# A change to a kernel

A Trainium2 kernel in Tile. Each change is traced through the code before it is run; then its result is given, and at the end why.

## The inputs

From the reference program:

~~~python
D_MODEL = 1024
BATCH = 1
SEQ = 2048
DEPTH = 1
CHUNK = 64
RWKV_HEADS = 16
RWKV_HEAD_DIM = 64
RWKV_WIDTH = RWKV_HEADS * RWKV_HEAD_DIM
DECAY_LORA = 64
ICLR_LORA = 64
S5_GROUPS = 32
S5_GROUP_DIM = 16
S5_WIDTH = S5_GROUPS * S5_GROUP_DIM
S5_STATE = 64
SHIFT_WIDTH = 3 * RWKV_WIDTH + DECAY_LORA + ICLR_LORA
IN_WIDTH = SHIFT_WIDTH + RWKV_WIDTH + 2 * S5_WIDTH + 2 * D_MODEL
SPLIT_POINTS = (SHIFT_WIDTH,
                SHIFT_WIDTH + RWKV_WIDTH,
                SHIFT_WIDTH + RWKV_WIDTH + S5_WIDTH,
                SHIFT_WIDTH + RWKV_WIDTH + 2 * S5_WIDTH,
                SHIFT_WIDTH + RWKV_WIDTH + 2 * S5_WIDTH + D_MODEL)
RWKV_SPLITS = (RWKV_WIDTH, 2 * RWKV_WIDTH, 3 * RWKV_WIDTH, 3 * RWKV_WIDTH + DECAY_LORA)
RMS_EPS = 1e-6
LNX_EPS = 64e-5
DT_MIN = 1e-3
DT_MAX = 1e-1
kernel_name = 'rwkv7_s5_gated_hybrid_block'
_first_inputs = setup_inputs
_narrow_inputs = setup_inputs
~~~

The reference program's inputs, by name, type and shape:

~~~text
x: float32 [1, 2048, 1024]
norm_g: float32 [1, 1024]
w_in: float32 [1, 1024, 7296]
mu_shift: float32 [1, 3200]
w0: float32 [1, 1024]
w_up: float32 [1, 64, 1024]
a0: float32 [1, 1024]
a_up: float32 [1, 64, 1024]
k_k: float32 [1, 1024]
k_a: float32 [1, 1024]
r_k: float32 [1, 16, 64]
lnx_g: float32 [1, 1024]
lnx_b: float32 [1, 1024]
lam_re: float32 [1, 32, 64]
lam_im: float32 [1, 32, 64]
log_dt: float32 [1, 32]
b_re: float32 [1, 32, 64, 16]
b_im: float32 [1, 32, 64, 16]
c_re: float32 [1, 32, 16, 64]
c_im: float32 [1, 32, 16, 64]
d_skip: float32 [1, 32, 16]
w_glu: float32 [1, 512, 1024]
b_glu: float32 [1, 1024]
p_a: float32 [1, 1024, 1024]
p_b: float32 [1, 512, 1024]
w_out: float32 [1, 1024, 1024]
final_g: float32 [1024]
~~~

## The kernel

This version passes the check below. Parts that the changes do not touch are left out, as marked.

~~~python
import math
from contextlib import ExitStack
import concourse.bass as bass
import concourse.tile as tile
from concourse import mybir
from concourse._compat import with_exitstack
from concourse.masks import make_identity
F32 = mybir.dt.float32
F32R = mybir.dt.float32r
AF = mybir.ActivationFunctionType
ALU = mybir.AluOpType
PSUM = bass.MemoryType.PSUM
DRAM = bass.MemoryType.DRAM
P = 128
T = 2048
D = 1024
NP = 8
TB = 512
NTB = T // TB
C = 64
NC = TB // C
G = 32
GB = 8
SC = 8
# ... lines 25 to 33 stand in the diff
@with_exitstack
def tile_rwkv7_s5_block(
    ctx: ExitStack,
    tc: tile.TileContext,
    x: bass.AP,
    norm_g: bass.AP,
    w_in: bass.AP,
# ... lines 41 to 65 left out
):
    nc = tc.nc
    pe, dve, act, pool, sp = nc.tensor, nc.vector, nc.scalar, nc.gpsimd, nc.sync
# ... lines 69 to 72 left out
    wp = ctx.enter_context(tc.tile_pool(name="wp", bufs=2))
    psg = ctx.enter_context(tc.tile_pool(name="psg", bufs=2, space=PSUM))
    psm = ctx.enter_context(tc.tile_pool(name="psm", bufs=3, space=PSUM))
# ... lines 76 to 87 left out
    def ctile(name, shape, dt=F32):
        return const.tile(shape, dt, tag=name, name=name)
# ... lines 90 to 92 left out
    ones = wp.tile([P, 4, P], F32, tag="raw", name="ones")[:, 0, :]
# ... lines 94 to 97 left out
    amask = ctile("amask", [P, 2, C])
# ... lines 99 to 109 left out
    mhalf = ctile("mhalf", [P, 1])
# ... lines 111 to 113 left out
    prows = wp.tile([P, 4, P], F32, tag="raw", name="prows")[0:93, 0, :]
    o = 0
    for src, n in ((mu_shift, 25), (w0, 8), (a0, 8), (k_k, 8), (k_a, 8), (r_k, 8), (lnx_g, 8), (lnx_b, 8), (d_skip, 4), (b_glu, 8)):
# ... lines 117 to 119 left out
        sp.dma_start(out=prows[o:o + n, :], in_=s.rearrange("(n p) -> n p", p=P))
        o += n
    pps = psm.tile([P, 512], F32, tag="m", name="pps")
    pe.transpose(pps[:, 0:93], prows, ident[0:93, 0:93])
    prm = ctile("prm", [P, 93])
    dve.tensor_copy(prm, pps[:, 0:93])
    pd = ctile("pd", [P, 25 + 8 * 4 + 8])
    dve.tensor_scalar(out=pd[:, 0:25], in0=prm[:, 0:25], scalar1=-1.0, scalar2=1.0, op0=ALU.mult, op1=ALU.add)
# ... lines 128 to 133 stand in the diff
    def omm(i):
        return pd[:, i:i + 1]
# ... lines 136 to 151 stand in the diff
            hi, lo = w[k // 4]
            pe.matmul(ps, hi[:, k % 4, :], xhi[:, k, :], start=(k == 0), stop=False)
            pe.matmul(ps, hi[:, k % 4, :], xlo[:, k, :], start=False, stop=False)
            pe.matmul(ps, lo[:, k % 4, :], xhi[:, k, :], start=False, stop=(k == nk - 1))
            if k % n == n - 1:
                yield 3 * n
    def gemm(ps, w, xs, nk):
        for _ in gemm_g(ps, w, xs, nk):
            pass
    def split(hi, lo, src, scale=None):
        if scale is None:
            act.copy(hi, src)
            dve.tensor_tensor(out=lo, in0=src, in1=hi.bitcast(F32), op=ALU.subtract)
        else:
            act.activation(out=hi, in_=src, func=AF.Copy, scale=scale)
            dve.scalar_tensor_tensor(out=lo, in0=src, scalar=scale, in1=hi.bitcast(F32), op0=ALU.mult, op1=ALU.subtract)
    with ExitStack() as ph1:
        one = ph1.enter_context(tc.tile_pool(name="one", bufs=1))
        up = ph1.enter_context(tc.tile_pool(name="up", bufs=2))
        u1 = ph1.enter_context(tc.tile_pool(name="u1", bufs=1))
        zp = ph1.enter_context(tc.tile_pool(name="zp", bufs=3))
        sm = ph1.enter_context(tc.tile_pool(name="sm", bufs=3))
        hp = ph1.enter_context(tc.tile_pool(name="hp", bufs=2))
        pst = ph1.enter_context(tc.tile_pool(name="pst", bufs=2, space=PSUM))
        pso = ph1.enter_context(tc.tile_pool(name="pso", bufs=1, space=PSUM))
        drx = ph1.enter_context(tc.tile_pool(name="drx", bufs=2, space=DRAM))
        carry = one.tile([P, 25], F32, tag="carry", name="carry")
        pool.memset(carry, 0.0)
# ... lines 180 to 210 stand in the diff
                    act.activation(out=junk, in_=xf, func=AF.Square, accum_out=ss[:, q:q + 1])
                dve.tensor_tensor(out=ss[:, 0:1], in0=ss[:, 0:1], in1=ss[:, 1:2], op=ALU.add)
                dve.tensor_scalar(out=ss[:, 0:1], in0=ss[:, 0:1], scalar1=1.0 / D, scalar2=1e-6, op0=ALU.mult, op1=ALU.add)
# ... lines 214 to 241 stand in the diff
                        for k in range(4):
                            kk_ = 4 * a + k
                            pe.matmul(ps, hi[:, k, :], xhi[:, kk_, :], start=(kk_ == 0), stop=False)
                            pe.matmul(ps, hi[:, k, :], xlo[:, kk_, :], start=False, stop=False)
                            pe.matmul(ps, lo[:, k, :], xhi[:, kk_, :], start=False, stop=(kk_ == 7))
# ... lines 247 to 261 stand in the diff
                shift(ps, zl, 24)
                act.activation(out=zl[0:64], in_=zl[0:64], func=AF.Tanh)
                XW[tb] = hp.tile([P, TB], F32R, tag="xw", name=f"xw{tb}")
                XA[tb] = hp.tile([P, TB], F32R, tag="xa", name=f"xa{tb}")
                act.copy(XW[tb][0:64], zl[0:64])
                act.copy(XA[tb][64:128], zl[64:128])
                dve.tensor_tensor(out=XW[tb][64:128], in0=zl[0:64], in1=XW[tb][0:64].bitcast(F32), op=ALU.subtract)
                dve.tensor_tensor(out=XA[tb][0:64], in0=zl[64:128], in1=XA[tb][64:128].bitcast(F32), op=ALU.subtract)
            return [Job(w_in[:, 3072:3200], tbs, f"lora{tbs[0]}", fin)]
        def rkv(p, tbs):
            jobs = []
            for i, key in enumerate(("r", "k", "v")):
                def fin(tb, ps, i=i, key=key):
                    dst = zp.tile([P, TB], F32, tag=key, name=f"z{key}{tb}_{p}")
                    shift(ps, dst, i * 8 + p)
                    Z[p, tb, key] = dst
                jobs.append(Job(w_in[:, i * D + p * P:i * D + (p + 1) * P], tbs, f"{key}{p}{tbs[0]}", fin))
            return jobs
        base = {"u": 4224, "ga": 3200, "gb": 4736, "ma": 5248, "mb": 6272}
        def extra(kind, i, tbs):
            c0 = base[kind] + i * P
            def fin(tb, ps):
                nm = f"{kind}{i}_{tb}"
                t = u1.tile([P, TB], F32, tag="sq", bufs=2, name="ex" + nm)
# ... lines 286 to 291 stand in the diff
                    pool.dma_start(out=us_d[i][:, :, tb * 64:(tb + 1) * 64], in_=t.rearrange("p (s c) -> p s c", s=SC))
                else:
                    act.activation(out=t, in_=ps, func=AF.Tanh, scale=0.5)
                    dst = sa_d if kind == "ma" else sb_d
# ... lines 296 to 301 stand in the diff
            for i, src in enumerate((w_up, a_up)):
                for j in range(2):
                    sp.dma_start(out=lraw[64 * j:64 * j + 64, i, :], in_=src[0, :, p * P:(p + 1) * P])
            lhi = wp.tile([P, 2, P], F32R, tag="lhi", bufs=1, name="lhi" + n)
            llo = wp.tile([P, P], F32R, tag="llo", bufs=1, name="llo" + n)
            act.copy(lhi, lraw)
            for j in range(2):
                dve.tensor_tensor(out=llo[HS[j]], in0=lraw[HS[j], j, :], in1=lhi[HS[j], j, :].bitcast(F32), op=ALU.subtract)
            LW[p, half] = (lhi, llo)
        def prep1(p, tb):
            n = f"_{p}_{tb}"
            r, k, v = Z[p, tb, "r"], Z[p, tb, "k"], Z.pop((p, tb, "v"))
            xw, xa = XW[tb], XA[tb]
            u = U[p, tb] = dict(v=v)
            lhi, llo = LW[p, tb // 2]
            psi = psm.tile([P, TB], F32, tag="m", name="psi" + n)
            pe.matmul(psi, lhi[:, 1, :], xa, start=True, stop=False)
# ... lines 319 to 362 stand in the diff
            u = U[p, tb]
            po = u["po"]
            y = u1.tile([P, TB], F32, tag="y", name="y" + n)
            act.copy(y, po)
            u["y"] = y
        def post1b(p, tb):
            n = f"_{p}_{tb}"
            u = U[p, tb]
            sq = u1.tile([P, TB], F32, tag="ysq", name="ysq" + n)
            act.activation(out=sq, in_=u["y"], func=AF.Square)
# ... lines 373 to 418 stand in the diff
            y = u["y"]
            dve.scalar_tensor_tensor(out=y, in0=y, scalar=col(65, p), in1=u["rs"], op0=ALU.mult, op1=ALU.mult)
# ... lines 421 to 431 stand in the diff
                pas = [psm.tile([P, 4, 2 * C], F32, tag="m", name=f"A{n}_{c2}_{h}") for h in range(2)]
                for i in range(4):
                    c = 4 * c2 + i
                    for h in range(2):
# ... lines 436 to 442 stand in the diff
                            s0 = 64 * h + 32 * b
                            sp.dma_start(out=ld[h, b].rearrange("c s t -> s c t"), in_=at[s0:s0 + 32, :, h, 32 * b:32 * b + 32])
                yield
            ix = u1.tile([P, 32, 32], F32, tag="IX", name="IX" + n)
            ldf = ld.rearrange("h b c s t -> (h b c) s t")
            for q in range(4):
                sp.dma_start(out=ix[32 * q:32 * q + 32], in_=ldf)
            bt = up.tile([P, NC, 2, C], F32, tag="BT", name="BT" + n)
# ... lines 451 to 456 left out
            su = up.tile([P, NC, P], F32, tag="SU", name="SU" + n)
            u.update(su=su, at=at, bt=bt)
            pv = psm.tile([P, NC, C], F32, tag="m", name="pv" + n)
            for c in range(NC):
                for h in range(2):
                    pe.matmul(pv[HS[1 - h], c, :], v[HS[h], c * C:(c + 1) * C], cen[HS[h], HS[h]], start=True, stop=True)
            act.copy(su[64:128, :, 0:64], pv[64:128])
            act.copy(su[0:64, :, 64:128], pv[0:64])
# ... lines 465 to 483 stand in the diff
            for q in range(4):
                sp.dma_start(out=rdf[:, :, q, :], in_=rf[32 * q:32 * q + 32])
            r64 = up.tile([P, NC, C], F32, tag="R64", name="R64" + n)
            for h in range(2):
                for b in range(2):
                    s0 = 64 * h + 32 * b
                    sp.dma_start(out=r64[s0:s0 + 32, :, 32 * b:32 * b + 32], in_=rd[h, b].rearrange("c a q t -> (a q) c t"))
                pool.memset(r64[64 * h + 32:64 * h + 64, :, 0:32], 0.0)
# ... lines 492 to 501 stand in the diff
                    s0 = 64 * h
                    pe.matmul(pz[s0 + 32:s0 + 64, 32 * c:32 * c + 32], at[s0:s0 + 32, c, h, 32:64], t11[s0:s0 + 32, c, :], start=True, stop=True)
# ... lines 504 to 509 stand in the diff
            for c in range(NC):
                for h in range(2):
                    s0 = 64 * h
                    pe.matmul(pr[s0:s0 + 32, 32 * c:32 * c + 32], zt[s0 + 32:s0 + 64, c, :], r64[s0 + 32:s0 + 64, c, 32:64], start=True, stop=True)
            for h in range(2):
                s0 = 64 * h
                act.copy(r64[s0:s0 + 32, :, 32:64], pr[s0:s0 + 32, 0:256].rearrange("p (c t) -> p c t", t=32))
            yield
# ... lines 518 to 524 stand in the diff
                cur = su[:, c, :]
# ... lines 526 to 545 stand in the diff
                    pe.matmul(pn[HS[h], 0:C], bt[:, c, h, :], cur[:, HS[h]], start=True, stop=True)
                for h in range(2):
                    if c + 1 < NC:
                        nxt = su[HS[h], c + 1, HS[h]]
                    elif tb % 2 == 0:
                        nxt = U[p, tb + 1]["su"][HS[h], 0, HS[h]]
                    else:
                        nxt = ust[HS[h], p, :]
                    dve.scalar_tensor_tensor(out=nxt, in0=pn[HS[h], 0:C], scalar=dec[HS[h]], in1=us[HS[h]], op0=ALU.mult, op1=ALU.add)
                for h in range(2):
                    pe.matmul(oc[HS[h]], cur[:, HS[h]], at[:, c, h, C:2 * C], start=False, stop=True)
                yield
        units = [(p, tb) for half in range(2) for p in range(NP) for tb in (2 * half, 2 * half + 1)]
        NU = len(units)
# ... lines 560 to 570 stand in the diff
        it = iter(exs)
        def take(n, tbs):
            return [extra(*next(it), tbs) for _ in range(n)]
        pro = lora(h0) + rkv(0, h0)
        pro2 = take(6, h0) + rkv(1, h0)
        for q, ne in zip(range(2, 8), (3, 4, 4, 4, 4, 3)):
# ... lines 577 to 657 stand in the diff
        sw = ph2.enter_context(tc.tile_pool(name="s5w", bufs=1))
        s2 = ph2.enter_context(tc.tile_pool(name="s5x", bufs=2))
        ya = ph2.enter_context(tc.tile_pool(name="ya", bufs=1))
        psx = ph2.enter_context(tc.tile_pool(name="psx", bufs=1, space=PSUM))
        psy = ph2.enter_context(tc.tile_pool(name="psy", bufs=2, space=PSUM))
        drs = ph2.enter_context(tc.tile_pool(name="drs", bufs=1, space=DRAM))
        def tt(o_, a, b, op, e=None):
            (e or dve).tensor_tensor(out=o_, in0=a, in1=b, op=op)
        MU, AD, SU = ALU.mult, ALU.add, ALU.subtract
        def st(name, shape=None):
            return one.tile(shape or [P, G], F32, tag=name, name=name)
# ... lines 669 to 677 left out
        sp.dma_start(out=dt, in_=log_dt[0].partition_broadcast(P))
# ... lines 679 to 727 left out
        for _ in range(2):
            tt(rho, rho, rho, MU)
        er, ei = st("er"), st("ei")
        for _ in range(3):
# ... lines 732 to 750 left out
        for i, s in enumerate((c_re, c_im)):
            cr = s2.tile([P, 4, C], F32, tag="cload", name=f"cl{i}")
            sp.dma_start(out=cr, in_=s[0].rearrange("(a g) h p -> (g h) a p", a=4))
            for a in range(4):
                ps = psm.tile([P, 512], F32, tag="m", name=f"cps{i}_{a}")
                pe.transpose(ps[0:64, 0:P], cr[:, a, :], ident)
                src = ps[0:64, 0:P].rearrange("p (g h) -> p g h", h=16)
# ... lines 758 to 878 left out
        def stage_a(tb):
            hi = ya.tile([P, 8, TB], F32R, tag="yhi", name=f"yhi{tb}")
            lo = ya.tile([P, 8, TB], F32R, tag="ylo", name=f"ylo{tb}")
            for q in range(4):
                raw = s2.tile([P, 8, P], F32, tag="yraw", name=f"yraw{tb}_{q}")
# ... lines 884 to 886 left out
            for m in range(8):
# ... lines 888 to 890 left out
                sg = s2.tile([P, TB], F32, tag="sg", name=f"sg{m}_{tb}")
# ... lines 892 to 897 left out
    with ExitStack() as ph3:
        wo = ph3.enter_context(tc.tile_pool(name="wo", bufs=1))
        e2 = ph3.enter_context(tc.tile_pool(name="e2", bufs=2))
        e1 = ph3.enter_context(tc.tile_pool(name="e1", bufs=1))
        pso = ph3.enter_context(tc.tile_pool(name="psout", bufs=1, space=PSUM))
        fgb = wo.tile([P, D], F32, tag="fgb", name="fgb")
        sp.dma_start(out=fgb, in_=final_g.partition_broadcast(P))
        whi = wo.tile([P, 8, D], F32R, tag="wohi", name="wohi")
        wlo = wo.tile([P, 8, D], F32R, tag="wolo", name="wolo")
        for k in range(8):
            raw = e2.tile([P, 8, P], F32, tag="xres", name=f"woraw{k}")
# ... lines 909 to 911 left out
        for tb in range(NTB):
            hi = e1.tile([P, 4, TB], F32R, tag="yshi", name=f"yshi{tb}")
            lo = e1.tile([P, 4, TB], F32R, tag="yslo", name=f"yslo{tb}")
            for k in range(4):
                raw = e2.tile([P, TB], F32, tag="sgb", name=f"ysraw{tb}_{k}")
# ... lines 917 to 971 left out
def kernel(**inputs):
# ... lines 973 to 979 left out
    for name in _INS:
        a = _np.ascontiguousarray(inputs[name])
        arrays[f"in_{name}_dram"] = a
        args.append(nc.dram_tensor(f"in_{name}_dram", a.shape, _mybir.dt.from_np(a.dtype), kind="ExternalInput").ap())
    for i, (shape, dtype) in enumerate(_OUTS):
        dt = _mybir.dt.from_np(_np.dtype(dtype))
        args.append(nc.dram_tensor(f"out_{i}_dram", shape, dt, kind="ExternalOutput").ap())
# ... lines 987 to 991 left out
~~~

## The check

Each version is built for the chip and then run in the instruction-level simulator with its race detector on. The run must end, and the outputs must be finite and agree with the reference within bounds. A version can fail by a data race, a semaphore race, a deadlock, NaN or inf, wrong values, a read of memory that it has not written, or a refusal by the build. The simulator fills memory that was never written with NaN and refuses most reads of bytes that still belong to an earlier tile. Tile gives a tile its slot at its first write; tiles of one tag take their slots in the order in which the code first writes them, while other ready work may be reordered; a deadlock over slots is found when the kernel is built.

## Change 1, to the kernel above

~~~diff
--- before.py
+++ after.py
@@ -25,9 +25,9 @@
 NCH = T // SC
 EH = math.exp(-0.5)
 MAGIC = 12582912.0
-MANUAL = {mybir.EngineType.PE}
 RATE = 6.75
-SKIP = (6, 7, 15, 16, 17)
+SKIP = ()
+SOLVE = 4
 C1 = 6.28125
 C2 = 0.0019350051879882812
 C3 = 2.0 * math.pi - C1 - C2
@@ -128,6 +128,9 @@
     dve.tensor_scalar(out=pd[:, 25:41], in0=prm[:, 25:41], scalar1=0.5, scalar2=None, op0=ALU.mult)
     dve.tensor_scalar(out=pd[:, 41:49], in0=prm[:, 49:57], scalar1=0.5, scalar2=None, op0=ALU.mult)
     dve.tensor_scalar(out=pd[:, 49:57], in0=prm[:, 49:57], scalar1=-0.5, scalar2=1.0, op0=ALU.mult, op1=ALU.add)
+    pd2 = ctile("pd2", [P, 57])
+    dve.tensor_scalar(out=pd2[:, 41:49], in0=prm[:, 41:49], scalar1=0.5, scalar2=None, op0=ALU.mult)
+    dve.tensor_scalar(out=pd2[:, 49:57], in0=prm[:, 41:49], scalar1=-1.0, scalar2=None, op0=ALU.mult)
     dve.tensor_scalar(out=pd[:, 57:65], in0=prm[:, 85:93], scalar1=0.5, scalar2=None, op0=ALU.mult)
     def mu(i):
         return prm[:, i:i + 1]
@@ -136,16 +139,20 @@
     def col(base, i, tl=None):
         tl = prm if tl is None else tl
         return tl[:, base + i:base + i + 1]
-    def load_w(src, nk, name):
-        parts = []
+    def dma_w(src, nk, name):
+        raws = []
         for a in range(0, nk, 4):
             raw = wp.tile([P, 4, P], F32, tag="raw", name=f"raw_{name}_{a}")
             pool.dma_start(out=raw, in_=src[a * P:(a + 4) * P, :].rearrange("(k p) c -> p k c", p=P))
-            hi = wp.tile([P, 4, P], F32R, tag="whi", bufs=3, name=f"whi_{name}_{a}")
-            lo = wp.tile([P, 4, P], F32R, tag="wlo", bufs=3, name=f"wlo_{name}_{a}")
-            split(hi, lo, raw)
-            parts.append((hi, lo))
-        return parts
+            raws.append(raw)
+        return raws
+    def split_w(raw, name):
+        hi = wp.tile([P, 4, P], F32R, tag="whi", bufs=3, name=f"whi_{name}")
+        lo = wp.tile([P, 4, P], F32R, tag="wlo", bufs=3, name=f"wlo_{name}")
+        split(hi, lo, raw)
+        return hi, lo
+    def load_w(src, nk, name):
+        return [split_w(raw, f"{name}_{i}") for i, raw in enumerate(dma_w(src, nk, name))]
     def gemm_g(ps, w, xs, nk, n=2):
         xhi, xlo = xs
         for k in range(nk):
@@ -180,31 +187,30 @@
         ust = one.tile([P, NP, C], F32, tag="ust", name="ust")
         pool.memset(ust, 0.0)
         HS = (slice(0, 64), slice(64, 128))
-        selr = one.tile([P, 4, 32], F32, tag="selr", name="selr")
+        selr = one.tile([P, 32], F32, tag="selr", name="selr")
         pool.memset(selr, 0.0)
-        for q in range(3):
-            for h in range(2):
-                pool.memset(selr[HS[h], q, 2 * q + h:2 * q + h + 1], 1.0)
-        scv = one.tile([P, 2], F32, tag="scv", name="scv")
-        pool.memset(scv[0:64, 0:1], 1.0)
-        pool.memset(scv[64:128, 0:1], 1.0 / 64)
-        pool.memset(scv[0:64, 1:2], 0.0)
-        pool.memset(scv[64:128, 1:2], 64e-5)
+        for h in range(2):
+            pool.memset(selr[HS[h], h:h + 1], 1.0)
+        onec = one.tile([P, 1], F32, tag="onec", name="onec")
+        pool.memset(onec, 1.0)
         def c3(t):
             return t.rearrange("p (c t) -> p c t", t=C)
         H, XW, XA, Z, GT, U = {}, {}, {}, {}, {}, {}
         ngb = one.tile([P, D], F32, tag="ngb", name="ngb")
         sp.dma_start(out=ngb, in_=norm_g[0].partition_broadcast(P))
-        def phase_a(tb):
+        def phase_a(tb, early):
             hhi = hp.tile([P, 8, TB], F32R, tag="hhi", name=f"hhi{tb}")
             hlo = hp.tile([P, 8, TB], F32R, tag="hlo", name=f"hlo{tb}")
             H[tb] = (hhi, hlo)
-            for j in range(TB // P):
+            def front(j):
                 t0 = tb * TB + j * P
                 ss = sm.tile([P, 2], F32, tag="ss", name=f"ss_{tb}_{j}")
                 xs = []
                 for q in range(2):
-                    xf = wp.tile([P, 4, P], F32, tag="raw", name=f"x_{tb}_{j}_{q}").rearrange("p k c -> p (k c)")
+                    if early:
+                        xf = zp.tile([P, TB], F32, tag="rk"[q], name=f"x_{tb}_{j}_{q}")
+                    else:
+                        xf = wp.tile([P, 4, P], F32, tag="raw", name=f"x_{tb}_{j}_{q}").rearrange("p k c -> p (k c)")
                     sp.dma_start(out=xf, in_=x[t0:t0 + P, 512 * q:512 * q + 512])
                     xs.append(xf)
                     junk = psm.tile([P, 512], F32, tag="m", name=f"junk_{tb}_{j}_{q}")
@@ -214,28 +220,50 @@
                 pool.tensor_tensor(out=ss[:, 0:1], in0=ss[:, 0:1], in1=mhalf, op=ALU.pow)
                 for q in range(2):
                     dve.scalar_tensor_tensor(out=xs[q], in0=xs[q], scalar=ss[:, 0:1], in1=ngb[:, 512 * q:512 * q + 512], op0=ALU.mult, op1=ALU.mult)
-                yield
+                return xs
+            def back(j, xs):
                 for q in range(2):
                     ps = psm.tile([P, 4, P], F32, tag="m", name=f"tps_{tb}_{j}_{q}")
                     for i in range(4):
                         pe.transpose(ps[:, i, :], xs[q][:, i * P:(i + 1) * P], ident)
                     split(hhi[:, 4 * q:4 * q + 4, j * P:(j + 1) * P], hlo[:, 4 * q:4 * q + 4, j * P:(j + 1) * P], ps)
+            nx = front(0)
+            yield
+            for j in range(TB // P):
+                more = j + 1 < TB // P
+                if early:
+                    cur, nx = nx, front(j + 1) if more else None
+                    back(j, cur)
+                else:
+                    back(j, nx)
+                    yield
+                    nx = front(j + 1) if more else None
                 yield
         def shift(ps, dst, ci):
             act.activation(out=dst, in_=ps, func=AF.Copy, scale=omm(ci))
             dve.scalar_tensor_tensor(out=dst[:, 1:TB], in0=ps[:, 0:TB - 1], scalar=mu(ci), in1=dst[:, 1:TB], op0=ALU.mult, op1=ALU.add)
             dve.scalar_tensor_tensor(out=dst[:, 0:1], in0=carry[:, ci:ci + 1], scalar=mu(ci), in1=dst[:, 0:1], op0=ALU.mult, op1=ALU.add)
             act.copy(carry[:, ci:ci + 1], ps[:, TB - 1:TB])
+        late = []
+        def flush():
+            while late:
+                late.pop(0)()
         class Job:
             def __init__(self, src, tbs, name, fin):
-                self.src, self.tbs, self.name, self.fin, self.w = src, tbs, name, fin, None
-            def load(self):
-                if self.w is None:
-                    self.w = load_w(self.src, 8, self.name)
+                self.src, self.tbs, self.name, self.fin = src, tbs, name, fin
+                self.raws, self.w = None, []
+            def dma(self):
+                if self.raws is None:
+                    self.raws = dma_w(self.src, 8, self.name)
+            def split(self, i):
+                self.dma()
+                while len(self.w) <= i:
+                    self.w.append(split_w(self.raws[len(self.w)], f"{self.name}_{len(self.w)}"))
             def run(self):
-                self.load()
                 pss = [psg.tile([P, TB], F32, tag="g", name=f"p{self.name}_{tb}") for tb in self.tbs]
-                for a, (hi, lo) in enumerate(self.w):
+                for a in range(2):
+                    self.split(a)
+                    hi, lo = self.w[a]
                     for i, tb in enumerate(self.tbs):
                         xhi, xlo = H[tb]
                         ps = pss[i]
@@ -247,15 +275,41 @@
                             if k == 1:
                                 yield
                         if a == 1:
-                            self.fin(tb, ps)
+                            late.append(lambda tb=tb, ps=ps: self.fin(tb, ps))
                         yield
         class Free:
             def __init__(self, gen):
                 self.gen = gen
-            def load(self):
+            def dma(self):
+                pass
+            def split(self, i):
                 pass
             def run(self):
                 yield from self.gen
+        def stream(js):
+            none = Free(())
+            js = list(js) + [none, none]
+            js[0].split(1)
+            js[1].dma()
+            for i, j in enumerate(js[:-2]):
+                nxt, nx2 = js[i + 1], js[i + 2]
+                if isinstance(j, Free):
+                    nxt.split(1)
+                    for _ in j.run():
+                        flush()
+                        yield
+                    nx2.dma()
+                    continue
+                ny = 4 * len(j.tbs)
+                for y, _ in enumerate(j.run()):
+                    if y == ny // 4:
+                        nxt.split(0)
+                    if y == ny - 2:
+                        nxt.split(1)
+                        nx2.dma()
+                    flush()
+                    yield
+            flush()
         def lora(tbs):
             def fin(tb, ps):
                 zl = u1.tile([P, TB], F32, tag="sq", bufs=2, name=f"zl{tb}")
@@ -286,6 +340,7 @@
                 if kind == "gb" or kind == "ga":
                     act.activation(out=t, in_=ps, func=AF.Tanh, scale=0.5)
                     dve.scalar_tensor_tensor(out=t, in0=t, scalar=1.0, in1=ps, op0=ALU.add, op1=ALU.mult)
+                    GA.add((kind, i, tb))
                     pool.dma_start(out=(gb_d if kind == "gb" else ga_d)[tb][i * P:(i + 1) * P, :], in_=t)
                 elif kind == "u":
                     act.copy(t.rearrange("p (s c) -> p c s", s=SC), ps.rearrange("p (c s) -> p c s", s=SC))
@@ -296,6 +351,7 @@
                     pool.dma_start(out=dst[tb][i * P:(i + 1) * P, :], in_=t)
             return Job(w_in[:, c0:c0 + P], tbs, f"{kind}{i}{tbs[0]}", fin)
         LW = {}
+        GA = set()
         def lora_w(p, half):
             n = f"_{p}_{half}"
             lraw = wp.tile([P, 2, P], F32, tag="lraw", bufs=1, name="lraw" + n)
@@ -319,44 +375,48 @@
             pe.matmul(psi, llo[64:128, :], xa[64:128, :], start=False, stop=True)
             th = u1.tile([P, TB], F32, tag="tha", name="tha" + n)
             act.activation(out=th, in_=psi, func=AF.Tanh, bias=col(33, p, pd), scale=0.5)
-            sq = u1.tile([P, TB], F32, tag="sq", bufs=2, name="sq" + n)
-            act.activation(out=sq, in_=k, func=AF.Square, scale=col(41, p))
-            u["sq"] = sq
             psw = psm.tile([P, TB], F32, tag="m", name="psw" + n)
             pe.matmul(psw, lhi[:, 0, :], xw, start=True, stop=False)
             pe.matmul(psw, llo[0:64, :], xw[0:64, :], start=False, stop=True)
             g = u1.tile([P, TB], F32, tag="G", name="G" + n)
             act.activation(out=g, in_=psw, func=AF.Tanh, bias=col(25, p, pd), scale=0.5)
-            dve.tensor_scalar(out=g, in0=g, scalar1=-EH / 2, scalar2=-EH / 2, op0=ALU.mult, op1=ALU.add)
+            act.activation(out=g, in_=g, func=AF.Copy, bias=-EH / 2, scale=-EH / 2)
+            sq = u1.tile([P, TB], F32, tag="sq", bufs=2, name="sq" + n)
+            act.activation(out=sq, in_=k, func=AF.Square, scale=col(41, p))
+            yield
+            kh = u1.tile([P, TB], F32, tag="kh", name="kh" + n)
+            act.activation(out=kh, in_=th, func=AF.Identity, bias=col(49, p, pd), scale=col(41, p, pd))
             dve.tensor_tensor_scan(out=g, data0=smask.rearrange("p c t -> p (c t)"), data1=g, initial=0.0, op0=ALU.mult, op1=ALU.add)
+            dve.scalar_tensor_tensor(out=th, in0=th, scalar=1.0, in1=k, op0=ALU.add, op1=ALU.mult)
             eg = u1.tile([P, TB], F32, tag="eG", name="eG" + n)
             act.activation(out=eg, in_=g, func=AF.Exp)
-            dec = sm.tile([P, NC, 1], F32, tag="dec", name="dec" + n)
-            dve.tensor_copy(dec, c3(eg)[:, :, C - 1:C])
             en = g
             act.activation(out=en, in_=g, func=AF.Exp, scale=-1.0)
-            kh = u1.tile([P, TB], F32, tag="kh", name="kh" + n)
-            dve.tensor_scalar(out=kh, in0=th, scalar1=col(41, p, pd), scalar2=col(49, p, pd), op0=ALU.mult, op1=ALU.add)
+            yield
+            pss = psm.tile([P, TB], F32, tag="m", name="pss" + n)
+            for c in range(NC):
+                for h in range(2):
+                    pe.matmul(pss[HS[h], c:c + 1], sq[HS[h], c * C:(c + 1) * C], onec[HS[h], :], start=True, stop=True)
             dve.tensor_tensor(out=kh, in0=k, in1=kh, op=ALU.mult)
+            dd = sm.tile([P, NC], F32, tag="dd", name="dd" + n)
+            dve.tensor_scalar(out=dd, in0=pss[:, 0:NC], scalar1=1e-24, scalar2=None, op0=ALU.max)
+            dve.reciprocal(dd, dd)
+            yield
             bk = u1.tile([P, NC, 3, C], F32, tag="BK", name="BK" + n)
             dve.tensor_tensor(out=bk[:, :, 1, :], in0=c3(kh), in1=c3(en), op=ALU.mult)
             dve.scalar_tensor_tensor(out=kh, in0=r, scalar=col(57, p), in1=kh, op0=ALU.mult, op1=ALU.mult)
-            u["rk"] = kh
-            u["dec"] = dec
-            yield
-            ar = up.tile([P, NC, 2 * C], F32, tag="AR", name="AR" + n)
+            yield
+            dve.scalar_tensor_tensor(out=bk[:, :, 0, :], in0=c3(th), scalar=col(41, p, pd2), in1=c3(en), op0=ALU.mult, op1=ALU.mult)
+            act.copy(bk[:, :, 2, :], bk[:, :, 0, :])
+            yield
+            dec = sm.tile([P, NC, 1], F32, tag="dec", name="dec" + n)
+            dve.tensor_copy(dec, c3(eg)[:, :, C - 1:C])
+            ar = up.tile([P, NC, 2 * C], F32, tag="AR", bufs=3, name="AR" + n)
+            dve.scalar_tensor_tensor(out=ar[:, :, 1:C], in0=c3(k)[:, :, 1:C], scalar=col(49, p, pd2), in1=c3(eg)[:, :, 0:C - 1], op0=ALU.mult, op1=ALU.mult)
+            dve.tensor_scalar(out=ar[:, :, 0:1], in0=c3(k)[:, :, 0:1], scalar1=col(49, p, pd2), scalar2=None, op0=ALU.mult)
+            yield
             dve.tensor_tensor(out=ar[:, :, C:2 * C], in0=c3(r), in1=c3(eg), op=ALU.mult)
-            rn = u["rn"]
-            kk = rn
-            dve.scalar_tensor_tensor(out=kk, in0=k, scalar=col(41, p), in1=rn, op0=ALU.mult, op1=ALU.mult)
-            dve.scalar_tensor_tensor(out=ar[:, :, 1:C], in0=c3(kk)[:, :, 1:C], scalar=-1.0, in1=c3(eg)[:, :, 0:C - 1], op0=ALU.mult, op1=ALU.mult)
-            dve.tensor_scalar(out=ar[:, :, 0:1], in0=c3(kk)[:, :, 0:1], scalar1=-1.0, scalar2=None, op0=ALU.mult)
-            dve.scalar_tensor_tensor(out=kk, in0=th, scalar=1.0, in1=kk, op0=ALU.add, op1=ALU.mult)
-            dve.scalar_tensor_tensor(out=bk[:, :, 0, :], in0=c3(kk), scalar=0.5, in1=c3(en), op0=ALU.mult, op1=ALU.mult)
-            act.copy(bk[:, :, 2, :], bk[:, :, 0, :])
-            rkv_ = u["rkb"]
-            dve.tensor_tensor(out=rkv_, in0=rkv_, in1=v, op=ALU.mult)
-            u.update(bk=bk, ar=ar, rkv=rkv_)
+            u.update(rk=kh, dec=dec, dd=dd, bk=bk, ar=ar)
             yield
         def post1(p, tb):
             n = f"_{p}_{tb}"
@@ -373,46 +433,43 @@
             u["ysq"] = sq
             gt = GT[p, tb] = u1.tile([P, TB], F32, tag="gt", name="gt" + n)
             sp.dma_start(out=gt, in_=ga_d[tb][p * P:(p + 1) * P, :])
+        def bcast2(dst, src):
+            for h in range(2):
+                sp.dma_start(out=dst[HS[h]], in_=src[h].partition_broadcast(64))
         def sums(a, b, i):
             ps = psm.tile([P, TB], F32, tag="m", name=f"sums{i}")
-            srcs = [(0, U[a]["sq"]), (1, U[a]["rk"])] if a else []
             if b:
-                srcs.append((2, U[b]["ysq"]))
-            lo_, hi_ = 32 * srcs[0][0], 32 * srcs[-1][0] + 32
-            for q, t in srcs:
-                pe.matmul(ps[32 * q:32 * q + 32, :], selr[:, q, :], t, start=True, stop=True)
+                pe.matmul(ps[0:32, :], selr, U[b]["ysq"], start=True, stop=True)
+            if a:
+                pe.matmul(ps[32:64, :], selr, U[a]["rk"], start=True, stop=True)
             rows = u1.tile([P, TB], F32, tag="ysq", name=f"rows{i}")
-            for q, _ in srcs:
-                dve.tensor_copy(rows[32 * q:32 * q + 32], ps[32 * q:32 * q + 32]) if q != 1 else act.copy(rows[32:64], ps[32:64])
-            sd = drx.tile([6, TB], F32, tag="sd", name=f"sd{i}")
-            sd2 = drx.tile([4, TB], F32, tag="sd2", name=f"sd2{i}")
-            for q, _ in srcs:
-                sp.dma_start(out=sd[2 * q:2 * q + 2, :], in_=rows[34 * q:34 * q + 2, :])
-            cmp_ = sm.tile([P, 16], F32, tag="cmp", name=f"cmp{i}")
+            yield
+            sd = drx.tile([4, TB], F32, tag="sd", name=f"sd{i}")
+            sd2 = drx.tile([2, TB], F32, tag="sd2", name=f"sd2{i}")
+            if b:
+                dve.tensor_copy(rows[0:32], ps[0:32])
+                sp.dma_start(out=sd[0:2, :], in_=rows[0:2, :])
             if a:
-                sp.dma_start(out=cmp_[0:64], in_=sd[0:2].rearrange("r (a b) -> (r a) b", b=16))
+                act.copy(rows[32:64], ps[32:64])
+                sp.dma_start(out=sd[2:4, :], in_=rows[32:34, :])
             if b:
-                sp.dma_start(out=cmp_[64:128], in_=sd[4:6].rearrange("r (a b) -> (r a) b", b=16))
-            ps_ = slice(0 if a else 64, 128 if b else 64)
-            dve.tensor_scalar(out=cmp_[ps_], in0=cmp_[ps_], scalar1=scv[ps_, 0:1], scalar2=scv[ps_, 1:2], op0=ALU.mult, op1=ALU.add)
-            dve.tensor_scalar(out=cmp_[ps_], in0=cmp_[ps_], scalar1=1e-24, scalar2=None, op0=ALU.max)
-            pool.tensor_tensor(out=cmp_[ps_], in0=cmp_[ps_], in1=mhalf[ps_].to_broadcast([ps_.stop - ps_.start, 16]), op=ALU.pow)
+                cmp_ = sm.tile([P, 8], F32, tag="cmp", name=f"cmp{i}")
+                sp.dma_start(out=cmp_, in_=sd[0:2].rearrange("r (a b) -> (r a) b", b=8))
             if a:
-                sp.dma_start(out=sd2[0:2].rearrange("r (a b) -> (r a) b", b=16), in_=cmp_[0:64])
+                rkb = U[a]["rkb"] = up.tile([P, TB], F32, tag="rkv", bufs=3, name=f"rkb{i}")
+                bcast2(rkb, sd[2:4])
+            yield
             if b:
-                sp.dma_start(out=sd2[2:4].rearrange("r (a b) -> (r a) b", b=16), in_=cmp_[64:128])
+                dve.tensor_scalar(out=cmp_, in0=cmp_, scalar1=1.0 / 64, scalar2=64e-5, op0=ALU.mult, op1=ALU.add)
+                pool.tensor_tensor(out=cmp_, in0=cmp_, in1=mhalf.to_broadcast([P, 8]), op=ALU.pow)
+                sp.dma_start(out=sd2.rearrange("r (a b) -> (r a) b", b=8), in_=cmp_)
+                rs = U[b]["rs"] = u1.tile([P, TB], F32, tag="ysq", name=f"rs{i}")
+                bcast2(rs, sd2)
+            yield
             if a:
-                rn = u1.tile([P, TB], F32, tag="rn", name=f"rn{i}")
-                rkb = up.tile([P, TB], F32, tag="rkv", bufs=3, name=f"rkb{i}")
-                for h in range(2):
-                    sp.dma_start(out=rkb[HS[h]], in_=sd[2 + h].partition_broadcast(64))
-                    sp.dma_start(out=rn[HS[h]], in_=sd2[h].partition_broadcast(64))
-                U[a]["rn"], U[a]["rkb"] = rn, rkb
-            if b:
-                rs = u1.tile([P, TB], F32, tag="ysq", name=f"rs{i}")
-                for h in range(2):
-                    sp.dma_start(out=rs[HS[h]], in_=sd2[2 + h].partition_broadcast(64))
-                U[b]["rs"] = rs
+                rkv_ = U[a]["rkv"] = rkb
+                dve.tensor_tensor(out=rkv_, in0=rkb, in1=U[a]["v"], op=ALU.mult)
+            yield
         def post2(p, tb):
             n = f"_{p}_{tb}"
             u = U.pop((p, tb))
@@ -421,11 +478,11 @@
             dve.scalar_tensor_tensor(out=y, in0=u["rkv"], scalar=col(73, p), in1=y, op0=ALU.add, op1=ALU.add)
             dve.scalar_tensor_tensor(out=y, in0=y, scalar=0.5, in1=GT.pop((p, tb)), op0=ALU.mult, op1=ALU.mult)
             sp.dma_start(out=ya_d[tb][p * P:(p + 1) * P, :], in_=y)
-        am = amask.rearrange("p a t -> p (a t)").unsqueeze(1).to_broadcast([P, 4, 2 * C])
+        am = amask.rearrange("p a t -> p (a t)").unsqueeze(1)
         def prep2(p, tb):
             n = f"_{p}_{tb}"
             u = U[p, tb]
-            bk, ar, v = u["bk"], u["ar"], u["v"]
+            bk, ar, v, dd = u["bk"], u["ar"], u["v"], u["dd"]
             at = up.tile([P, NC, 2, 2 * C], F32, tag="AT", name="AT" + n)
             ld = drx.tile([2, 2, NC, 32, 32], F32, tag="ld", name="ld" + n)
             for c2 in range(NC // 4):
@@ -436,7 +493,12 @@
                         pe.matmul(pas[h][:, i, :], bk[HS[h], c, h:h + 2, :].rearrange("p a s -> p (a s)"), ar[HS[h], c, :], start=True, stop=True)
                 cs_ = slice(4 * c2, 4 * c2 + 4)
                 for h in range(2):
-                    dve.tensor_tensor(out=at[:, cs_, h, :], in0=pas[h], in1=am, op=ALU.mult)
+                    o_ = HS[1 - h]
+                    for i in range(4):
+                        c = 4 * c2 + i
+                        act.activation(out=at[HS[h], c, h, 0:C], in_=pas[h][HS[h], i, 0:C], func=AF.Copy, scale=dd[HS[h], c:c + 1])
+                    dve.tensor_tensor(out=at[o_, cs_, h, 0:C], in0=pas[h][o_, :, 0:C], in1=am[o_, :, 0:C].to_broadcast([C, 4, C]), op=ALU.mult)
+                    dve.tensor_tensor(out=at[:, cs_, h, C:2 * C], in0=pas[h][:, :, C:2 * C], in1=am[:, :, C:2 * C].to_broadcast([P, 4, C]), op=ALU.mult)
                 if c2 == 1:
                     for h in range(2):
                         for b in range(2):
@@ -465,19 +527,19 @@
             if tb % 2 == 0:
                 for h in range(2):
                     pool.tensor_copy(su[HS[h], 0, HS[h]], ust[HS[h], p, :])
-            yield
             rf = u1.tile([P, 8, 32], F32, tag="RF", name="RF" + n)
             tm = u1.tile([P, 8, 32], F32, tag="TM", name="TM" + n)
             pool.memset(rf, 0.0)
             for q in range(4):
                 pool.memset(rf[32 * q:32 * q + 32].rearrange("p a t -> p (a t)")[:, q:q + 36 * 7 + 1:36], 1.0)
+            yield
             for s in range(31):
                 na, nt = s // 4 + 1, 31 - s
                 dve.tensor_tensor(
                     out=tm[:, 0:na, 0:nt], in0=rf[:, 0:na, s:s + 1].to_broadcast([P, na, nt]),
                     in1=ix[:, s:s + 1, s + 1:32].to_broadcast([P, na, nt]), op=ALU.mult)
                 dve.tensor_tensor(out=rf[:, 0:na, s + 1:32], in0=rf[:, 0:na, s + 1:32], in1=tm[:, 0:na, 0:nt], op=ALU.add)
-                if s % 6 == 5:
+                if s % SOLVE == SOLVE - 1:
                     yield
             rd = drx.tile([2, 2, NC, 8, 4, 32], F32, tag="rd", name="rd" + n)
             rdf = rd.rearrange("h b c a q t -> (h b c) a q t")
@@ -492,10 +554,12 @@
             u["r64"] = r64
             yield
             yield
+            yield
             t11 = u1.tile([P, NC, 32], F32, tag="TM", name="T11" + n)
             zt = u1.tile([P, NC, 32], F32, tag="RF", name="ZT" + n)
             for h in range(2):
                 dve.transpose(t11[64 * h:64 * h + 32], r64[64 * h:64 * h + 32, :, 0:32])
+            yield
             pz = psm.tile([P, TB], F32, tag="m", name="pz" + n)
             for c in range(NC):
                 for h in range(2):
@@ -504,6 +568,7 @@
             for h in range(2):
                 s0 = 64 * h + 32
                 act.copy(zt[s0:s0 + 32].rearrange("p c t -> p (c t)"), pz[s0:s0 + 32, 0:256])
+            for h in range(2):
                 pool.tensor_copy(at[HS[h], :, h, 0:C], ar[HS[h], :, 0:C])
             yield
             pr = psm.tile([P, TB], F32, tag="m", name="pr" + n)
@@ -518,7 +583,7 @@
         def scan(p, tb):
             n = f"_{p}_{tb}"
             u = U[p, tb]
-            ar, at, r64, bt, decs, su = (u[k] for k in ("ar", "at", "r64", "bt", "dec", "su"))
+            ar, at, r64, bt, decs, dd, su = (u[k] for k in ("ar", "at", "r64", "bt", "dec", "dd", "su"))
             po = u["po"] = pso.tile([P, TB], F32, tag="o", name="po" + n)
             for c in range(NC):
                 dec = decs[:, c, :]
@@ -526,20 +591,20 @@
                 px = pst.tile([P, 512], F32, tag="st", name=f"px{n}_{c}")
                 for h in range(2):
                     pe.matmul(px[HS[h], 0:C], at[:, c, h, 0:C], cur[:, HS[h]], start=True, stop=True)
-                oc = po[:, c * C:(c + 1) * C]
-                for h in range(2):
-                    pe.matmul(oc[HS[h]], cur[HS[h], HS[h]], ar[HS[h], c, C:2 * C], start=True, stop=False)
-                us = sm.tile([P, C], F32, tag="us", name=f"us{n}_{c}")
-                for h in range(2):
-                    pool.tensor_scalar(out=us[HS[h]], in0=cur[HS[h], HS[h]], scalar1=dec[HS[h]], scalar2=None, op0=ALU.mult)
                 rh = sm.tile([P, C], F32, tag="rh", name=f"rh{n}_{c}")
                 dve.tensor_copy(rh, px[:, 0:C])
+                us = sm.tile([P, C], F32, tag="us", name=f"us{n}_{c}")
+                for h in range(2):
+                    pool.tensor_scalar(out=us[HS[h]], in0=cur[HS[h], HS[h]], scalar1=dec[HS[h]], scalar2=None, op0=ALU.mult)
                 yield
+                oc = po[:, c * C:(c + 1) * C]
+                for h in range(2):
+                    pe.matmul(oc[HS[h]], cur[HS[h], HS[h]], ar[HS[h], c, C:2 * C], start=True, stop=False)
                 pu = pst.tile([P, 512], F32, tag="st", name=f"pu{n}_{c}")
                 for h in range(2):
                     pe.matmul(pu[HS[h], 0:C], r64[HS[h], c, :], rh[HS[h]], start=True, stop=True)
-                dve.tensor_copy(cur[0:64, 0:64], pu[0:64, 0:C])
-                act.copy(cur[64:128, 64:128], pu[64:128, 0:C])
+                dve.tensor_scalar(out=cur[0:64, 0:64], in0=pu[0:64, 0:C], scalar1=dd[0:64, c:c + 1], scalar2=None, op0=ALU.mult)
+                act.activation(out=cur[64:128, 64:128], in_=pu[64:128, 0:C], func=AF.Copy, scale=dd[64:128, c:c + 1])
                 yield
                 pn = pst.tile([P, 512], F32, tag="st", name=f"pn{n}_{c}")
                 for h in range(2):
@@ -560,11 +625,13 @@
         def drain(g):
             for _ in g:
                 pass
-        exs = [("u", i) for i in range(4)] + [("ga", 0), ("gb", 0), ("ga", 1), ("gb", 1), ("gb", 2), ("gb", 3)]
+        exs = [("ga", 0), ("u", 0), ("ga", 1), ("u", 1), ("u", 2), ("u", 3), ("ga", 2), ("gb", 0), ("gb", 1), ("ga", 3), ("gb", 2), ("gb", 3)]
         rest = [("ma", i) for i in range(8)] + [("mb", i) for i in range(8)]
-        for q in range(2, 8):
-            exs += [("ga", q)] + rest[:2]
-            rest = rest[2:]
+        exs += rest[:1]
+        rest = rest[1:]
+        for q, m in zip(range(4, 8), (2, 3, 2, 3)):
+            exs += [("ga", q)] + rest[:m]
+            rest = rest[m:]
         exs += rest
         h0, h1 = (0, 1), (2, 3)
         jobs = []
@@ -577,81 +644,61 @@
             jobs += take(ne, h0) + rkv(q, h0)
         xs = list(it)
         jobs += [extra(*e, (0,)) for e in xs]
-        jobs += [Free(phase_a(2))] + [extra(*e, (1,)) for e in xs]
-        jobs += lora((2,)) + rkv(0, (2,)) + [Free(phase_a(3))] + lora((3,)) + rkv(0, (3,))
+        jobs += [Free(phase_a(2, False))] + [extra(*e, (1,)) for e in xs]
+        jobs += lora((2,)) + rkv(0, (2,)) + [Free(phase_a(3, False))] + lora((3,)) + rkv(0, (3,))
         it = iter(exs)
         for q, ne in zip(range(1, 8), (2, 4, 3, 4, 3, 4, 3)):
             jobs += take(ne, h1) + rkv(q, h1)
         jobs += take(len(list(exs)) - 23, h1)
-        def stream(js):
-            for i, j in enumerate(js):
-                j.load()
-                g = j.run()
-                first = True
-                for _ in g:
-                    if first and i + 1 < len(js):
-                        js[i + 1].load()
-                    first = False
-                    yield
-        with tc.manual_schedule(engines=MANUAL):
+        with tc.manual_schedule():
             for tb in h0:
-                drain(phase_a(tb))
+                drain(phase_a(tb, True))
             drain(stream(pro))
-            gm = stream(pro2)
+            gm = stream(pro2 + jobs)
             lora_w(0, 0)
-            p1 = prep1(*units[0])
-            next(p1)
-            sums(units[0], None, "s0")
-            for _ in range(16):
-                next(gm, None)
-            drain(p1)
-            p2 = prep2(*units[0])
-            for i in range(24):
-                next(p2, None)
-                next(gm, None)
-                next(gm, None)
-                if i == 18:
-                    p1 = prep1(*units[1])
-                    next(p1)
-                if i == 20:
-                    sums(units[1], None, "s1")
-            drain(p2)
-            drain(gm)
-            gm = stream(jobs)
+            for _ in prep1(*units[0]):
+                next(gm)
+                next(gm)
             credit = 0.0
             rate = RATE * 4 / 24
-            for n in range(NU + 1):
-                sc = scan(*units[n]) if n < NU else iter(())
-                p2 = prep2(*units[n + 1]) if n + 1 < NU else iter(())
+            none = iter(())
+            for n in range(-1, NU + 1):
+                sc = scan(*units[n]) if 0 <= n < NU else none
+                p2 = prep2(*units[n + 1]) if n + 1 < NU else none
                 a = units[n + 2] if n + 2 < NU else None
-                b = units[n - 1] if 1 <= n <= NU else None
+                b = units[n - 1] if 1 <= n else None
+                a2 = units[n + 1] if n + 1 < NU else None
+                p1, sg = none, none
                 for slot in range(24):
-                    if slot == 0:
-                        drain(p1)
-                        if b:
-                            post1(*b)
+                    if slot == 0 and b:
+                        post1(*b)
+                    if slot == 1 and b:
+                        while ("ga", *b) not in GA:
+                            next(gm)
+                        post1b(*b)
                     next(sc, None)
                     if slot >= 1 and slot not in SKIP:
                         next(p2, None)
-                    if slot == 22 and b:
+                    if slot == 3 and (a2 or b):
+                        sg = sums(a2, b, f"{n}")
+                    if slot in (3, 4, 7, 11):
+                        next(sg, None)
+                    if slot == 10 and b:
                         post2(*b)
                     if slot == 5 and a and a[1] % 2 == 0:
                         lora_w(a[0], a[1] // 2)
+                    if slot == 13 and a:
+                        while (*a, "v") not in Z:
+                            next(gm)
+                        p1 = prep1(*a)
+                    next(p1, None)
                     credit += rate
                     while credit >= 1:
                         credit -= 1
                         next(gm, None)
-                    if slot == 12 and a:
-                        while (*a, "v") not in Z:
-                            next(gm)
-                        p1 = prep1(*a)
-                        next(p1)
-                    if slot == 13 and b:
-                        post1b(*b)
-                    if slot == 15 and (a or b):
-                        sums(a, b, f"{n}")
                 drain(sc)
                 drain(p2)
+                drain(p1)
             drain(gm)
     with ExitStack() as ph2:
         one = ph2.enter_context(tc.tile_pool(name="s5one", bufs=1))
~~~

### Trace

1. Hunks in order.
   - Constants: `MANUAL` goes, `SKIP = ()`, `SOLVE = 4`.
   - `pd2` [P,57] is added.
   - `load_w` is cut into `dma_w` and `split_w` (tags raw 2, whi/wlo 3).
   - `selr` shrinks to [P,32]; `scv` becomes `onec`.
   - `phase_a(tb, early)` stages x in zp tags r/k.
   - `late`, `Job` and `stream` are rewritten; `GA` is added.
   - `prep1` has seven segments, `dd` replaces `rn`, and AR takes 3 buffers.
   - `sums` becomes a generator, `sd` [4,TB], `sd2` [2,TB].
   - `prep2` splits the mask work; the scan applies `dd`.
   - The main loop runs n = -1..32 under `tc.manual_schedule()`.

2. With program order kept, a slot deadlock needs a tile written before an older tile's last access is emitted. Weights first. A two-tb Job has ny = 8. `nxt.split(0)` at y=2 takes the third whi slot. `nxt.split(1)` at y=6 needs the slot of the current a=0 part, whose matmuls ended at y=3. `nx2.dma()` follows both splits, so both raw slots are released. A one-tb Job has ny = 4: y=1 comes after a=0 ends, and y=2 splits the rest. Closed.

3. `Free(phase_a(2, False))`: the Job before it issues the raws of the Job after it, and `nxt.split(1)` drains them before `front(0)` takes raw. Each later `front` follows `back`, so two slots suffice. The early path holds two x tiles per tag r/k out of three.

4. psg has 2 slots. `late` gets a fin before the yield, and `flush()` runs just after it. Both fins of a Job are emitted before the next Job's matmuls write.

5. zp tag v, 3 slots: can gm run too far ahead? The v of unit n+1 is last read in `sums` segment 4, slot 11 of iteration n. So v[n+3] may be written before then and v[n+4] after. gm advances 6.75*4 = 27 yields an iteration, after 14 at the start. v[2] falls at yield 70 and is forced at slot 13 of n=0 (about 55 otherwise); v[3] at 72 is in range. With n=2 starting near 109, v[4], v[5] come at 118 and 120, slots 8 to 10; v[5] is exactly n+3 and takes v[2]'s slot, freed at n=1. Near the end v[30], v[31] come at about 824 and 826, early in n=28: again n+3. r is freed at slot 19 and stays inside its three slots. The counts close.

6. Does `while ("ga", *b) not in GA` force gm past that? ga0 ends in the first 8 yields. In the second half ga0 is at about 480, needed at n=17 (start about 524); ga7 at about 834, needed at n=31 (about 900). It forces nothing.

7. XW/XA have 2 slots. XW[2] is written near yield 436, about n=14, and `prep1` of units[14], units[15] is emitted at n=12, n=13. Safe.

8. Single-slot tags. kh lives from slot 14 to `sums` at slot 3 of the next iteration, before the next prep1. ysq passes post1b (slot 1), matmul (3), rows (4), rs (7), post2 (10), each written after the last read of the previous one. BK is read early in prep2 and rewritten at slot 16. RF's moved memset follows the previous ZT's final matmul, since p2 was drained.

9. Three-slot tags. At slot 18 of n, AR serves n (scan), n+1, n+2: exactly 3. dec and dd likewise. rkv at slot 4 serves n-1 (until slot 10), n, n+1: 3. The `sums` ps of tag m stays live from slot 3 to 4; the `pas` pair comes at slots 1 and 2, so three banks hold. psg 2 + psm 3 + pst 2 + pso 1 = 8 banks.

10. po has one buffer: `post1` copies it at slot 0 before the scan's first write to the next po, now in segment 2. `oc` still reads `cur[HS[h], HS[h]]` before the `pu` result overwrites it.

11. Is the new algebra right? `pss[HS[h], c:c+1]` has lhsT sq (K=64, M=64) and rhs onec: the squared norm of token t on partition t. dd = 1/max(norm², 1e-24). The a rows are -k_k·k and the b rows 0.5·k_k·(th+1)·k, unnormalised. With u = rn·u', the state needs b'·dd·u', and the solve needs A' with row s scaled by dd[s]. `at[HS[h], c, h, 0:C]` gets `scale=dd[HS[h], c:c+1]`, and `cur` gets pu times dd. BT and the r block then need no norm. It matches.

12. That b–a block now lacks the mask. The solve reads `ix[:, s:s+1, s+1:32]`, strictly above the diagonal; the coupling reads rows 0:32 by columns 32:64. `pool.tensor_copy(at[HS[h], :, h, 0:C], ar...)` then overwrites the block. The k rows keep `am[o_, :, 0:C]`. No unmasked entry is used in the printed lines.

13. Written before read: pd2 columns 41:57 only, and only those are used. `sd[0:2]` is read only under b, `sd[2:4]` only under a. cmp_ is 2*64 = 128 rows of 8. ar is filled at 0:1, 1:C and C:2C. At n=-1 `sums(units[0])` finds rk from the initial prep1.

14. Operands: kh uses Identity for an AP bias, and Copy takes a float bias. Each DVE instruction has at most one PSUM tensor input, which the Trainium skill's PSUM page requires. The pool ops touch SBUF only. Each `pss` matmul has `start=True, stop=True`, so `start=True` clears nothing live. ACT and DVE share the pas bank; Tile orders a same-bank pair.

15. Space in bytes per partition: hp 73728, zp 18432, up 55296, u1 30720, one 6432, wp 18944, sm about 1920: 205472. The Trainium skill gives about 208 KiB, leaving about 7300. Known constants (ident, amask, smask, prm, pd, pd2, cen, mhalf) come to about 4500. The rest of const is left out; net growth is near 2 KiB.

16. Forecast: no fault found. The riskiest access is v's fourth tile against its three slots under full manual order, closed by `rkv_` at slot 11 with the counts of step 5. The remaining doubt is unseen constants and the argument-free `manual_schedule()`. A pass is expected.

Verdict before the run: it passes the check (chance of passing: 80 in 100).

### Result

The version passed the check.

## Why change 1 passed

A near version deadlocked:

~~~text
DeadlockException: Deadlock detected!
Tile x_3_1_1_12328 (needed by I-12329, InstDMACopy from kernel.py::214) is waiting for a slot of tag 'sq' of pool 'u1' (bufs=2); all of that tag's slots are held by sq_0_2_12293, x_3_1_0_12324.
If the tiles on a line above must be live at the same time, raise bufs= for their tag or give some of them another tag.
  line 1028, in kernel: with _tile.TileContext(nc) as tc:
~~~

From that version to this one:

~~~diff
--- before.py
+++ after.py
@@ -211,5 +211,5 @@
                         xf = zp.tile([P, TB], F32, tag="rk"[q], name=f"x_{tb}_{j}_{q}")
                     else:
-                        xf = u1.tile([P, TB], F32, tag="sq", bufs=2, name=f"x_{tb}_{j}_{q}")
+                        xf = wp.tile([P, 4, P], F32, tag="raw", name=f"x_{tb}_{j}_{q}").rearrange("p k c -> p (k c)")
                     sp.dma_start(out=xf, in_=x[t0:t0 + P, 512 * q:512 * q + 512])
                     xs.append(xf)
@@ -341,4 +341,5 @@
                     act.activation(out=t, in_=ps, func=AF.Tanh, scale=0.5)
                     dve.scalar_tensor_tensor(out=t, in0=t, scalar=1.0, in1=ps, op0=ALU.add, op1=ALU.mult)
+                    GA.add((kind, i, tb))
                     pool.dma_start(out=(gb_d if kind == "gb" else ga_d)[tb][i * P:(i + 1) * P, :], in_=t)
                 elif kind == "u":
@@ -351,4 +352,5 @@
             return Job(w_in[:, c0:c0 + P], tbs, f"{kind}{i}{tbs[0]}", fin)
         LW = {}
+        GA = set()
         def lora_w(p, half):
             n = f"_{p}_{half}"
@@ -624,9 +626,11 @@
             for _ in g:
                 pass
-        exs = [("u", i) for i in range(4)] + [("ga", 0), ("gb", 0), ("ga", 1), ("gb", 1), ("gb", 2), ("gb", 3)]
+        exs = [("ga", 0), ("u", 0), ("ga", 1), ("u", 1), ("u", 2), ("u", 3), ("ga", 2), ("gb", 0), ("gb", 1), ("ga", 3), ("gb", 2), ("gb", 3)]
         rest = [("ma", i) for i in range(8)] + [("mb", i) for i in range(8)]
-        for q in range(2, 8):
-            exs += [("ga", q)] + rest[:2]
-            rest = rest[2:]
+        exs += rest[:1]
+        rest = rest[1:]
+        for q, m in zip(range(4, 8), (2, 3, 2, 3)):
+            exs += [("ga", q)] + rest[:m]
+            rest = rest[m:]
         exs += rest
         h0, h1 = (0, 1), (2, 3)
@@ -670,4 +674,6 @@
                         post1(*b)
                     if slot == 1 and b:
+                        while ("ga", *b) not in GA:
+                            next(gm)
                         post1b(*b)
                     next(sc, None)
~~~

The place most easily broken is `front(j)` on its late path. It writes two x tiles, and both stay live across a `yield` until `back` transposes them, so a two-slot tag that it borrows for both must have both slots to itself for that time.

The near version borrowed `sq` of `u1`, bufs=2. `prep1` writes its own `sq` there and holds it over two yields until the `pss` matmuls. The main loop steps `gm` between those yields, so `phase_a(3, False)` runs inside that span. The message shows it: `sq_0_2_12293` and `x_3_1_0_12324` hold both slots and `x_3_1_1_12328` waits. Under `tc.manual_schedule()` the matmuls that free `sq_0_2` are likely queued behind work that needs the x tile; the message names the holders, not that chain.

The passing line takes `tag="raw"` from `wp`. In the main loop only weight loads and `front` write that tag, and both run inside the one generator `gm`. Before a `Free` job runs, `nxt.split(1)` consumes the next Job's two raws; `nx2.dma()` comes after it ends. Each later `front` follows `back`, so two slots suffice.

What remains in `sq` fits: each `fin` finishes its tile before it returns, so at most one is live beside `prep1`'s. The deciding rule, slots at first write in code order, comes from the stated Tile behaviour and the message.

On a chip. No chip run of this version is shown, and a pass in the simulator leaves that open.

The trace in hindsight. Step 3 decided it: it followed `raw` through `Free`, `nxt.split(1)` and `back`, the very spot where the near version stuck. Step 5 misplaces two pairs of writes. The first is v[4], v[5] "at 118 and 120, slots 8 to 10". Iteration n=2 starts at yield 110 and each slot adds 1.125, so they fall in slots 7 and 8. The second is v[30], v[31] "early in n=28": with the yields that the `v` wait forces, 824 yields are done when n=28 starts, so v[30] comes in the last slot of n=27 and only v[31] in n=28. Three v tiles still suffice. Step 8 covers tags with one slot and leaves out `sq`, which `prep1` shares with the fins. Step 15 rested partly on unprinted constants; the build settles that space and the argument-free `manual_schedule()` in the checker.

To carry over. When a tile in a generator stays live across yields, check that its tag's slots cover it together with every tile of that tag that interleaved generators may hold at that point. Moving it to a tag that only the same generator writes during that time removes the interleaving.
